# A change to a kernel

A Trainium2 kernel in Tile. Each change is traced through the code before it is run; then its result is given, and at the end why.

## The inputs

From the reference program:

~~~python
D_MODEL = 1024
BATCH = 1
SEQ = 1024
DEPTH = 1
DEC_BATCH = 1
DEC_SEQ = 512
PAST_LEN = 128
GRID_W = 64
N_HEADS = 8
HEAD_DIM = 64
D_ATT = N_HEADS * HEAD_DIM
NA_KH = 8
NA_KW = 16
BAND_W = 2 * NA_KW
N_COL_BLOCKS = GRID_W // NA_KW
SSM_GROUP = 16
D_SSM = 512
N_GROUPS = D_SSM // SSM_GROUP
STATE_P = 64
DT_MIN = 1e-3
DT_MAX = 1e-1
D_FF = 2816
CONV_W = 3
D_IN = 3 * D_ATT + D_SSM + 2 * D_MODEL
EPS = 1e-6
NEG_BIG = -1e30
kernel_name = 'hybrid_natten_s5_encoder'
_drawn_inputs = setup_inputs
def setup_inputs(seed: int = 0) -> dict:
    key = jax.random.key(seed)
    ks = jax.random.split(key, 32)
    f32 = jnp.float32
    def nrm(k, shape, scale):
        return jax.random.normal(k, shape, f32) * scale
    n = jnp.arange(STATE_P, dtype=f32)
    return {
        'x_prompt': nrm(ks[0], (BATCH, SEQ, D_MODEL), 1.0),
        'x_sample': nrm(ks[1], (DEC_BATCH, DEC_SEQ, D_MODEL), 1.0),
        'g_mix_pre': 1.0 + nrm(ks[2], (DEPTH, D_MODEL), 0.05),
        'g_mix_post': 1.0 + nrm(ks[3], (DEPTH, D_MODEL), 0.05),
        'w_in': nrm(ks[4], (DEPTH, D_MODEL, D_IN), D_MODEL ** -0.5),
        'attn_rpb': nrm(ks[5], (DEPTH, N_HEADS, 2 * NA_KH - 1, 2 * NA_KW - 1), 0.02),
        'ssm_lam_re': -0.5 + nrm(ks[6], (DEPTH, 2, N_GROUPS, STATE_P), 0.01),
        'ssm_lam_im': math.pi * n + nrm(ks[7], (DEPTH, 2, N_GROUPS, STATE_P), 0.01),
        'ssm_log_dt': jax.random.uniform(ks[8], (DEPTH, 2, N_GROUPS), f32,
                                         minval=math.log(DT_MIN), maxval=math.log(DT_MAX)),
        'ssm_b_re': nrm(ks[9], (DEPTH, 2, N_GROUPS, STATE_P, SSM_GROUP), (2 * SSM_GROUP) ** -0.5),
        'ssm_b_im': nrm(ks[10], (DEPTH, 2, N_GROUPS, STATE_P, SSM_GROUP), (2 * SSM_GROUP) ** -0.5),
        'ssm_c_re': nrm(ks[11], (DEPTH, 2, N_GROUPS, SSM_GROUP, STATE_P), (2 * STATE_P) ** -0.5),
        'ssm_c_im': nrm(ks[12], (DEPTH, 2, N_GROUPS, SSM_GROUP, STATE_P), (2 * STATE_P) ** -0.5),
        'ssm_d': nrm(ks[13], (DEPTH, D_SSM), 1.0),
        'w_glu': nrm(ks[14], (DEPTH, D_SSM, D_SSM), D_SSM ** -0.5),
        'b_glu': nrm(ks[15], (DEPTH, D_SSM), 0.01),
        'w_branch_att': nrm(ks[16], (DEPTH, D_ATT, D_MODEL), D_ATT ** -0.5),
        'w_branch_ssm': nrm(ks[17], (DEPTH, D_SSM, D_MODEL), D_SSM ** -0.5),
        'w_out': nrm(ks[18], (DEPTH, D_MODEL, D_MODEL), D_MODEL ** -0.5),
        'g_ffn_pre': 1.0 + nrm(ks[19], (DEPTH, D_MODEL), 0.05),
        'g_ffn_post': 1.0 + nrm(ks[20], (DEPTH, D_MODEL), 0.05),
        'w_up': nrm(ks[21], (DEPTH, D_MODEL, 2 * D_FF), D_MODEL ** -0.5),
        'conv_w': nrm(ks[22], (DEPTH, CONV_W, 2 * D_FF), CONV_W ** -0.5),
        'conv_b': nrm(ks[23], (DEPTH, 2 * D_FF), 0.01),
        'w_down': nrm(ks[24], (DEPTH, D_FF, D_MODEL), D_FF ** -0.5),
    }
def setup_inputs(seed=0):
    import zlib
    import numpy as np
    out = dict(_drawn_inputs(seed))
    spreads = {}
    factors = {'attn_rpb': 8.0,
     'ssm_lam_re': 64.0,
     'b_glu': 8.0,
     'conv_b': 6.993,
     'ssm_b_re': 3.331,
     'ssm_b_im': 3.328,
     'ssm_c_re': 3.317,
     'ssm_c_im': 3.298}
    for name, (base, spread) in spreads.items():
        noise = np.random.default_rng([zlib.crc32(name.encode()), seed]).standard_normal(out[name].shape)
        drawn = base * np.exp(spread * noise) if base else spread * noise
        out[name] = __import__('jax').numpy.asarray(drawn.astype(out[name].dtype))
    for name, factor in factors.items():
        out[name] = (out[name] * factor).astype(out[name].dtype)
    return out
~~~

## The kernel

This version passes the check below. Parts that the changes do not touch are left out, as marked.

~~~python
import math
from contextlib import ExitStack
import concourse.bass as bass
import concourse.tile as tile
from concourse import mybir
from concourse.masks import make_identity
from concourse._compat import with_exitstack
F32 = mybir.dt.float32
F32R = mybir.dt.float32r
I32 = mybir.dt.int32
AF = mybir.ActivationFunctionType
ALU = mybir.AluOpType
# ... lines 13 to 16 left out
KT = DM // P
# ... lines 18 to 25 left out
Q = 8
# ... lines 27 to 29 left out
SEQS = (("p", 1024), ("s", 512))
C_P = 1024 // Q
C_S = 512 // Q
CC = C_P + C_S
# ... lines 34 to 36 left out
class Kern:
# ... lines 38 to 49 left out
    def pin(self, ins):
        return self.tc.keep_in_program_order(ins)
    def nm(self, s):
        self.uid += 1
        return f"{s}_{self.uid}"
# ... lines 55 to 59 left out
        mm(ps, lhsT=lh, rhs=rh, start=start, stop=False, **kw)
        mm(ps, lhsT=lh, rhs=rl, start=False, stop=False, **kw)
        mm(ps, lhsT=ll, rhs=rh, start=False, stop=stop, **kw)
# ... lines 63 to 73 left out
    def split_w(self, r):
# ... lines 75 to 78 left out
        self.loeng.tensor_tensor(lo, raw, hi.bitcast(F32), op=ALU.subtract)
# ... lines 80 to 82 left out
    def split(self, hi, lo, src):
        self.nc.scalar.copy(hi, src)
        self.nc.vector.tensor_tensor(lo, src, hi.bitcast(F32), op=ALU.subtract)
# ... lines 86 to 129 left out
    def rstd(self, pool, ss, n):
# ... lines 131 to 138 left out
        for _ in range(3):
# ... lines 140 to 175 left out
    def put(self, hi, lo, pt, g):
        self.nc.scalar.activation(hi, pt, AF.Copy, scale=g)
        self.nc.vector.scalar_tensor_tensor(lo, pt, g, hi.bitcast(F32), op0=ALU.mult, op1=ALU.subtract)
    def scaled(self, o, ps, r):
        self.nc.vector.tensor_tensor(o, ps, r, op=ALU.mult)
# ... lines 181 to 184 left out
        ps = [[self.bank(banks[i][h]) for i in range(2)] for h in range(2)]
# ... lines 186 to 230 left out
    def push(self, ft, h, nblk, evac, done=None):
        self.jobs.append([ft, h, nblk, evac, done, None, None])
# ... lines 233 to 240 left out
    def _steps(self):
        while self.jobs:
# ... lines 243 to 246 left out
            ft, (hh, hl), nblk, evac, done, (wh, wl), _ = j
            for b in range(nblk):
# ... lines 249 to 251 left out
                for k in range(KT):
                    self.mm3(ps, wh[:, k, :], wl[:, k, :], hh[k][:, sl], hl[k][:, sl], k == 0, k == KT - 1)
                    if k == KT - 1:
                        evac(b, ps)
                        if b == nblk - 1:
                            if done is not None:
                                done()
                            self.jobs.pop(0)
                    yield
    def fill(self, n=1):
        for _ in range(n):
# ... lines 263 to 268 left out
    def left(self):
        return sum(KT * j[2] for j in self.jobs)
# ... lines 271 to 276 left out
    def u_proj(self, pool, si, h):
        nc = self.nc
        nblk = SEQS[si][1] // 512
        C = SEQS[si][1] // Q
        c0 = 0 if si == 0 else C_P
        for j in range(4):
            us = pool.tile([P, 512], F32, tag="go", name=self.nm("us"), bufs=self.gob).rearrange("p (s c) -> p s c", s=Q)
            def ev(b, ps, us=us, c=slice(0, 512)):
                o = us[:, :, c.start // Q : c.stop // Q].rearrange("p s c -> p c s")
                self.scaled(o, *(x[:, c].rearrange("p (c s) -> p c s", s=Q) for x in (ps, self.rb)))
            def done(us=us, j=j):
                self.store_u(us, j, c0, C)
            self.push(FT_U + j, h, nblk, ev, done)
    def cexp(self, pool, a, b, w):
# ... lines 291 to 300 left out
        v.tensor_scalar(k, k, MG, None, op0=ALU.subtract)
# ... lines 302 to 307 left out
        v.tensor_scalar(t, t, MG, -2.0, op0=ALU.subtract, op1=ALU.mult)
# ... lines 309 to 326 left out
    def exp_acc(self, pool, out, x, w):
# ... lines 328 to 335 left out
        v.tensor_scalar(n, n, MG, None, op0=ALU.subtract)
# ... lines 337 to 348 left out
    def cmul(self, eng, pool, o_re, o_im, a_re, a_im, b_re, b_im, shape, conj=False):
# ... lines 350 to 352 left out
        eng.tensor_tensor(o_re, o_re, t1, op=ALU.add if conj else ALU.subtract)
# ... lines 354 to 356 left out
        eng.tensor_tensor(o_im, o_im, t2, op=ALU.subtract if conj else ALU.add)
    def ssm_params(self, pp, tp):
# ... lines 359 to 362 left out
        self.PwW = pp.tile([P, Q, 2, G], F32, tag="PwW", name="PwW")
# ... lines 364 to 367 left out
        if True:
# ... lines 369 to 442 left out
            v.tensor_scalar(m1, L[:, 1, 0], 1.0, None, op0=ALU.subtract)
# ... lines 444 to 449 left out
            v.tensor_tensor(fi, fi, t, op=ALU.subtract)
# ... lines 451 to 453 left out
    def load_u(self, pool, q, n=8, bufs=2):
        U = pool.tile([P, n, CC], F32, tag="U", name=self.nm("U"), bufs=bufs)
        for s in range(Q):
            self.nc.sync.dma_start(out=U[s * HC : (s + 1) * HC], in_=self.uD[q * n : (q + 1) * n, :, s].rearrange("g h c -> h g c"))
        return U
    def ssm_w(self, wpool, bi):
# ... lines 460 to 462 left out
        Wt = wpool.tile([P, 2, GB, Q, HC], F32, tag="Wt", name=self.nm("Wt"), bufs=1)
        sh = [P, GB, Q, HC]
# ... lines 465 to 480 left out
    def ssm_z(self, U, gg, bank):
# ... lines 482 to 485 left out
        for ri in range(2):
            nc.tensor.matmul(pz[:, ri * 256 : ri * 256 + CC], lhsT=W[:, gg % 2, ri], rhs=U[:, gg % 8], start=True, stop=True)
# ... lines 488 to 492 left out
    def ssm_scan(self, sp):
# ... lines 494 to 496 left out
        for k in range(1, C_P):
# ... lines 498 to 501 left out
            ops = []
            for c, gs in parts:
# ... lines 504 to 507 left out
                ops.append((m, t, prev, Z[:, c + k, :, gs], self.A4[:, :, :, gs]))
            for m, t, prev, cur, a4 in ops:
                v.tensor_tensor(m, prev, a4, op=ALU.mult)
            for m, t, prev, cur, a4 in ops:
                v.tensor_tensor(t, m[:, :, 0], m[:, :, 1], op=ALU.add)
            for m, t, prev, cur, a4 in ops:
                v.tensor_tensor(cur, cur, t, op=ALU.add)
            yield
    def ssm_e(self, yp, bi, bank):
        nc = self.nc
        GB = 4
        if bi == 0:
            self.BkT = [yp.tile([P, 2, GB, 48], F32, tag=f"Bk{i}", name=f"Bk{i}", bufs=1) for i in range(1)]
# ... lines 521 to 523 left out
        E = yp.tile([P, 2, GB, 10, HC], F32, tag="E", name=self.nm("E"), bufs=1)
# ... lines 525 to 528 left out
        self.cmul(nc.gpsimd, yp, E[:, 0], E[:, 1], cm[0], cm[1], pw[0], pw[1], sh[1:], conj=True)
# ... lines 530 to 534 left out
        yield
        Y = yp.tile([HC, GB, 15, HC], F32, tag="Ystr", name=self.nm("Ystr"), bufs=1)
# ... lines 537 to 548 left out
        for q in range(2):
            yv = Y[:, q::2]
            f0, b0 = 64 * q, 64 * q + 32
            nc.scalar.copy(yv[:, :, 7:15], pxv[f0 : f0 + HC, :, 0:8])
# ... lines 553 to 555 left out
        for s in range(Q):
            nc.sync.dma_start(out=self.tD[HC * s : HC * (s + 1), gs], in_=Y[:, :, 7 - s : 15 - s].rearrange("p g j h -> p g (j h)"))
        yield
    def ssm_y_init(self, yp):
        nc = self.nc
        self.Sx = []
        for i in range(2):
            S = yp.tile([P, 2, 4, CC], F32, tag=f"Sx{i}", name=f"Sx{i}", bufs=1)
# ... lines 564 to 569 left out
    def ssm_t(self, yp, q):
        Tm = yp.tile([P, 8, P], F32, tag="Tm", name=self.nm("Tm"), bufs=2)
        self.nc.sync.dma_start(out=Tm, in_=self.tD[:, q * 8 : (q + 1) * 8])
        return Tm
    def load_e(self, yp, bi):
        E = yp.tile([P, 2, 4, P], F32, tag="E2", name=self.nm("E2"), bufs=2)
        self.nc.sync.dma_start(out=E, in_=self.eD[:, :, 4 * bi : 4 * bi + 4].rearrange("r p g f -> p r g f"))
        return E
    def ssm_y(self, yp, bi, U, Tm, E, banks):
        nc = self.nc
        GB = 4
        Z = self.Z
        gs = slice(bi * GB, (bi + 1) * GB)
        S = self.Sx[bi % 2]
        for lo, C in ((0, C_P), (C_P, C_S)):
            z = Z[:, lo : lo + C - 1, :, gs].rearrange("p c r g -> p r g c")
            nc.scalar.copy(S[0:64, :, :, lo + 1 : lo + C], z[0:64])
            nc.vector.tensor_copy(S[64:128, :, :, lo : lo + C - 1], z[64:128, :, :, ::-1])
        if bi % 2 == 0:
            self.ys = self.ysp.tile([P, 8, CC], F32, tag="ys", name=self.nm("ys"), bufs=2)
        ys = self.ys
        yield
        for h in range(GB // 2):
            py = self.bank(banks[h % len(banks)])
            for g2 in range(2):
                g = 2 * h + g2
                gu = (bi * GB + g) % 8
                o = py[:, g2 * 256 : g2 * 256 + CC]
                m = nc.tensor.matmul(o, lhsT=Tm[:, gu], rhs=U[:, gu], start=True, stop=False)
                if g2 == 0:
                    self.pin(m)
                for ri in range(2):
                    nc.tensor.matmul(o, lhsT=E[:, ri, g], rhs=S[:, ri, g], start=False, stop=(ri == 1))
            y0 = (bi % 2) * GB + 2 * h
            nc.vector.tensor_copy(ys[:, y0 : y0 + 2], py.rearrange("p (g c) -> p g c", g=2)[:, :, 0:CC])
            yield
        if bi % 2 == 1:
            for t in range(Q):
                nc.gpsimd.dma_start(
                    out=self.yD[(bi - 1) * GB : (bi + 1) * GB, :, t, :].rearrange("g h c -> h g c"),
                    in_=ys[HC * t : HC * (t + 1)],
                )
    def bias_tables(self, bp):
# ... lines 613 to 617 left out
        nc.scalar.mul(z, z, -1.0)
# ... lines 619 to 630 left out
        for rg, c0, c1, base, k in ((0, 0, 12, -3, 1), (0, 8, 12, 10, -1), (1, 0, 4, -7, 1), (1, 0, 12, 14, -1)):
            w = rm[:, rg, c0:c1]
            nc.gpsimd.affine_select(out=w, in_=w, pattern=[[k, c1 - c0]], base=base + k * c0, channel_multiplier=k, compare_op=ALU.is_ge, fill=NEG)
        nc.gpsimd.dma_start(out=self.rmD, in_=rm.rearrange("p g k -> p (g k)"))
    def bias_init(self, bp):
        nc = self.nc
        sel = nc.gpsimd.affine_select
        NR = KH + 4
        bm = bp.tile([P, 3, NKC], F32, tag="bm", name="bm", bufs=1)
        rm = bp.tile([P, 2, NR], F32, tag="rmb", name="rmb", bufs=1)
        nc.sync.dma_start(out=rm, in_=bass.AP(self.rmD.tensor, self.rmD.offset, [[0, 16], [2 * NR, 8], [1, 2 * NR]]))
        nc.gpsimd.memset(bm, 0.0)
        for t, (lo, c1, hi) in enumerate(((-56, 16, 183), (-120, 0, 247), (-184, 0, 311))):
            w = bm[:, t, 0:16] if t == 2 else bm[:, t]
            sel(out=w, in_=w, pattern=[[8, w.shape[-1]]], base=lo, channel_multiplier=1, compare_op=ALU.is_ge, fill=NEG)
            w = bm[:, t, c1:NKC]
            sel(out=w, in_=w, pattern=[[-8, NKC - c1]], base=hi - 8 * c1, channel_multiplier=-1, compare_op=ALU.is_ge, fill=NEG)
        self.mask = {}
        for t in range(3):
            self.mask[1, 0, t] = bm[:, t].unsqueeze(1).to_broadcast([P, KH, NKC])
            for rg in range(2):
                m = bp.tile([P, NR, NKC], F32, tag=f"bm{rg}{t}", name=f"bm{rg}{t}", bufs=1)
                nc.gpsimd.tensor_tensor(
                    m, bm[:, t].unsqueeze(1).to_broadcast([P, NR, NKC]),
                    rm[:, rg].unsqueeze(2).to_broadcast([P, NR, NKC]), op=ALU.add,
                )
                self.mask[0, rg, t] = m
        self.braw = {}
    def nkr(self, si):
        return KH if si else KH + 4
    def bias_load(self, bp, si, hp, rg):
        n = self.nkr(si)
        for j in range(2):
            t = bp.tile([P, KH + 4, 48], F32, tag=f"br{j}", name=self.nm("br"), bufs=2)
            src = self.rpD[2 * hp + j, :, 4 - 4 * rg : 4 - 4 * rg + n, :]
            self.nc.sync.dma_start(
                out=t[:, 0:n].rearrange("p d c -> p (d c)"),
                in_=bass.AP(src.tensor, src.offset, [[23 * 48, 16], [48, 8], [1, n * 48]]),
            )
            self.braw[j, hp, si, rg] = t
    def bias_table(self, bp, si, hp, rg, j, t):
        n = self.nkr(si)
        tb = bp.tile([P, KH + 4, NKC], F32, tag=f"tb{j}", name=self.nm("tb"), bufs=3)
        b = self.braw[j, hp, si, rg][:, 0:n]
        self.nc.vector.tensor_tensor(tb[:, 0:n], b[:, :, 16 - 8 * t : 48 - 8 * t], self.mask[si, rg, t], op=ALU.add)
        return tb
    def unit(self, ap, hp, si, first=False):
        nc = self.nc
        N = SEQS[si][1]
        t0 = 0 if si == 0 else 1024
        nblk = N // 512
        qs = [self.qset[(self.qi + b) % len(self.qset)] for b in range(nblk)]
        self.qi += nblk
        kh = ap.tile([P, N], F32R, tag="kh", name=self.nm("kh"))
        kl = ap.tile([P, N], F32R, tag="kl", name=self.nm("kl"))
        V = ap.tile([P, 4, 4, P], F32, tag="V", name=self.nm("V"))
        def raw(ft, b):
            x = ap.tile([P, 512], F32, tag="raw", name=self.nm("raw"), bufs=3)
            nc.sync.dma_start(out=x, in_=self.pD[ft + hp, :, t0 + b * 512 : t0 + (b + 1) * 512])
            return x
        def qstep(b):
# ... lines 692 to 701 stand in the diff
            x = raw(FT_K, b)
            s = slice(b * 512, (b + 1) * 512)
            if first:
                nc.scalar.copy(kh[:, s], x)
            else:
                nc.gpsimd.tensor_copy(kh[:, s], x)
            eng = nc.vector if first else nc.gpsimd
            eng.tensor_tensor(kl[:, s], x, kh[:, s].bitcast(F32), op=ALU.subtract)
        vB = {}
        def vband(b, n):
            if n == 0:
                vB[b] = raw(FT_V, b), ap.tile([P, 4, 256], F32, tag="vB", name=self.nm("vB"), bufs=1)
            x, y = vB[b]
            o = y[:, n].rearrange("p (r c) -> p r c", c=NKC)
            x = x.rearrange("p (r c) -> p r c", c=GW)[:, :, BAND[n] : BAND[n] + NKC]
            if first:
                nc.scalar.copy(o, x)
            else:
                nc.gpsimd.tensor_copy(o, x)
        def vstep(g):
            pt = self.bank(self.tbanks[self.rr % len(self.tbanks)])
            self.rr += 1
            for n in range(4):
                nc.tensor.transpose(pt[:, n * P : (n + 1) * P], vB[g // 2][1][:, n, (g % 2) * P : (g % 2 + 1) * P], self.ident)
            nc.scalar.copy(V[:, g].rearrange("p i f -> p (i f)"), pt)
        tasks = [lambda b=b: kstep(b) for b in range(nblk)] + [lambda: qstep(0)]
        for b in range(nblk):
            tasks += [lambda b=b, n=n: (vband(b, n), vband(b, n + 1)) for n in (0, 2)]
            tasks += [lambda g=g: vstep(g) for g in (2 * b, 2 * b + 1)]
        tasks += [lambda b=b: qstep(b) for b in range(1, nblk)]
        return (qs, kh, kl, V), tasks
    def attention(self, ap, tbp, units):
        nc = self.nc
        S, T = {}, {}
        po = {}
        blocks = [(u, rg) for u, (si, _) in enumerate(units) for rg in range(SEQS[si][1] // 512)]
        seq = [(b, n) for b in range(len(blocks)) for n in range(4)]
        ops, tbs = {}, {}
        def score(b, n):
            u, rg = blocks[b]
            si = units[u][0]
            qs, kh, kl, V = ops[u]
            nr = self.nkr(si)
            qh, ql = qs[rg]
            pq = [self.bank(i) for i in self.AB[0][2 * ((4 * b + n) % (len(self.AB[0]) // 2)) :][:2]]
            nk = nr * NKC
            def o(j):
                return pq[j][:, 0:nk].rearrange("p (r c) -> p r c", c=NKC)
            def k(x, j):
                x = x.rearrange("p (r c) -> p r c", c=GW)
                return x[64 * j : 64 * j + 64, 4 * rg : 4 * rg + nr, BAND[n] : BAND[n] + NKC]
            for i, (x, y) in enumerate(((qh, kh), (qh, kl), (ql, kh))):
                for j in range(2):
                    m = nc.tensor.matmul(o(j), lhsT=x[64 * j : 64 * j + 64, n].rearrange("p q r -> p (q r)"), rhs=k(y, j), start=i == 0, stop=i == 2)
                    if i + j:
                        self.pin(m)
            sc = ap.tile([P, 2, 3 * P], F32, tag="sc", name=self.nm("sc"), bufs=3)
            mx = ap.tile([P, 3, 2], F32, tag="mx", name=self.nm("mx"), bufs=4)
            for j in range(2):
                x = sc[:, j, 0:nk]
                nc.vector.tensor_tensor_reduce(
                    out=x, in0=pq[j][:, 0:nk], in1=tbs[b, (n + 1) // 2, j][:, 0:nr].rearrange("p r c -> p (r c)"),
                    scale=1.0, scalar=3.0e38, op0=ALU.add, op1=ALU.min, accum_out=mx[:, 0, j : j + 1],
                )
                nc.scalar.activation(x, x, AF.Exp, bias=mx[:, 0, j : j + 1], scale=-1.0, accum_out=mx[:, 1, j : j + 1])
            nc.vector.reciprocal(mx[:, 2], mx[:, 1])
            for j in range(2):
                x = sc[:, j, 0:nk]
                nc.vector.tensor_scalar(x, x, mx[:, 2, j : j + 1], None, op0=ALU.mult)
            S[b, n] = sc
        def transp(b, n):
            sc = S.pop((b, n))
            nk = self.nkr(units[blocks[b][0]][0]) * NKC
            pT = self.aq.tile([P, 2, 3 * P], F32, tag="pT", name=self.nm("pT"), bufs=3)
            for j in range(2):
                pt = self.bank(self.AB[1][j])
                for i in range(nk // P):
                    nc.tensor.transpose(pt[:, i * P : (i + 1) * P], sc[:, j, i * P : (i + 1) * P], self.ident)
                nc.scalar.copy(pT[:, j, 0:nk], pt[:, 0:nk])
            T[b, n] = pT
        def value(b, n):
            u, rg = blocks[b]
            si, hp = units[u]
            V = ops[u][3]
            pT = T.pop((b, n))
            ng = self.nkr(si) // 4
            if n == 0:
                self.ab += 1
                po[0] = self.bank(self.AB[2][self.ab % len(self.AB[2])])
            o = po[0]
            for i in range(ng):
                for j in range(2):
                    nc.tensor.matmul(
                        o[64 * j : 64 * j + 64, n * P : (n + 1) * P],
                        lhsT=V[:, rg + i, n, 64 * j : 64 * j + 64],
                        rhs=pT[:, j, i * P : (i + 1) * P],
                        start=(i == 0),
                        stop=(i == ng - 1),
                    )
            if n == 3:
                ao = self.aq.tile([P, 512], F32, tag="ao", name=self.nm("ao"), bufs=1)
                nc.scalar.copy(ao.rearrange("p (r n q) -> p n q r", r=8, n=4), o.rearrange("p (n q r) -> p n q r", n=4, r=8)[:, :, ::-1, ::-1])
                t0 = (0 if si == 0 else 1024) + rg * 512
                nc.scalar.dma_start(out=self.aD[hp, :, t0 : t0 + 512], in_=ao)
        def load(b):
            u, rg = blocks[b]
            self.bias_load(tbp, *units[u], rg)
        def tables(b, t):
            u, rg = blocks[b]
            for j in range(2):
                tbs[b, t, j] = self.bias_table(tbp, *units[u], rg, j, t)
        def prep(u):
            si, hp = units[u]
            ops[u], t = self.unit(ap, hp, si, si == 1)
            return t
        self.ab = 0
# ... lines 818 to 824 stand in the diff
        for i in range(len(seq) + 3):
            if i < len(seq):
                b, n = seq[i]
                u, rg = blocks[b]
                last = b + 1 == len(blocks) or blocks[b + 1][0] != u
                if n == 0 and rg == 0 and u + 1 < len(units):
# ... lines 831 to 841 stand in the diff
                    tasks.pop(0)()
            if 0 <= i - 2 < len(seq):
                transp(*seq[i - 2])
            if 0 <= i - 3:
                value(*seq[i - 3])
            yield
    def stash(self, gp, h, fts):
        nc = self.nc
        for ft in fts:
            gos = []
            def ev(b, ps, ft=ft, gos=gos, c=slice(0, 512)):
                if c.start == 0:
                    gos.append(gp.tile([P, 512], F32, tag="go", name=self.nm("go"), bufs=self.gob))
                go = gos[-1]
                if self.rb is None:
                    nc.scalar.copy(go, ps)
                else:
                    self.scaled(go[:, c], ps[:, c], self.rb[:, c])
                if c.stop == 512:
                    nc.scalar.dma_start(out=self.pD[ft, :, 1024:1536], in_=go)
            self.push(ft, h, 1, ev)
    def prep_y(self, pp, t0, n=2):
        nc = self.nc
        T4 = [P, 4, 512]
        y1 = pp.tile(T4, F32, tag="y1", name=self.nm("y1"), bufs=1)
        yh = pp.tile(T4, F32R, tag="yh", name=self.nm("yh"), bufs=1)
        yl = pp.tile(T4, F32R, tag="yl", name=self.nm("yl"), bufs=1)
        c0 = t0 // Q
        for f0 in range(0, 4, n):
            yr = pp.tile([P, n, Q, 64], F32, tag="yr", name=self.nm("yr"), bufs=1)
# ... lines 872 to 886 stand in the diff
        T4 = [P, 4, 512]
        ah = pp.tile(T4, F32R, tag="ah", name=self.nm("ah"), bufs=1)
        al = pp.tile(T4, F32R, tag="al", name=self.nm("al"), bufs=1)
        for f in range(4):
            ar = pp.tile([P, 512], F32, tag="ar", name=self.nm("ar"), bufs=1)
            nc.sync.dma_start(out=ar, in_=self.aD[f, :, t0 : t0 + 512])
            self.split(ah[:, f], al[:, f], ar)
        return ah, al
    def glu_w(self, f2):
        wg = self.a["w_glu"][0].rearrange("(k p) f -> p k f", p=P)
        return self.load_w([wg[:, :, f2 * 256 : (f2 + 1) * 256]], [4, 256])
    def glu(self, pp, y, ws=None):
        nc, a = self.nc, self.a
        T4 = [P, 4, 512]
        y1, yh, yl = y
        zh = pp.tile(T4, F32R, tag="zh", name=self.nm("zh"), bufs=1)
        zl = pp.tile(T4, F32R, tag="zl", name=self.nm("zl"), bufs=1)
        for f2 in range(2):
            wh, wl = ws[f2] if ws else self.glu_w(f2)
            for ff in range(2):
                f = 2 * f2 + ff
                ps = self.bank(f)
                for k in range(4):
                    self.mm3(ps, wh[:, k, ff * P : (ff + 1) * P], wl[:, k, ff * P : (ff + 1) * P], yh[:, k], yl[:, k], k == 0, k == 3)
                sg = pp.tile([P, 512], F32, tag="m", name=self.nm("sg"), bufs=2)
                nc.scalar.activation(sg, ps, AF.Sigmoid, bias=self.bglu[:, f : f + 1])
                nc.vector.tensor_tensor(sg, sg, y1[:, f], op=ALU.mult)
                self.split(zh[:, f], zl[:, f], sg)
        return zh, zl
    def phase2(self, pm, pc, pp, z, att, t0, xsrc, mid=None, nxt=None):
        nc, a = self.nc, self.a
        zh, zl = z
        ah, al = att
        mh, ml = [], []
        wba = a["w_branch_att"][0].rearrange("(k p) f -> p k f", p=P)
        wbs = a["w_branch_ssm"][0].rearrange("(k p) f -> p k f", p=P)
        for j in range(8):
            s = slice(j * P, (j + 1) * P)
            wh, wl = self.load_w([wba[:, :, s], wbs[:, :, s]], [8, P])
            gt = pp.tile([P, 2, 512], F32, tag="gt", name=self.nm("gt"), bufs=2)
            nc.sync.dma_start(out=gt, in_=self.pD[FT_G + j :: 8, :, t0 : t0 + 512].rearrange("a p t -> p a t"))
            nc.scalar.activation(gt, gt, AF.Sigmoid)
            pa, pb = self.bank((2 * j + 4) % 6), self.bank((2 * j + 5) % 6)
            for k in range(4):
                self.mm3(pa, wh[:, k], wl[:, k], ah[:, k], al[:, k], k == 0, k == 3)
            for k in range(4):
                self.mm3(pb, wh[:, 4 + k], wl[:, 4 + k], zh[:, k], zl[:, k], k == 0, k == 3)
            nc.vector.tensor_tensor(gt[:, 0], pa, gt[:, 0], op=ALU.mult)
            nc.vector.tensor_tensor(gt[:, 1], pb, gt[:, 1], op=ALU.mult)
            m = pp.tile([P, 512], F32, tag="m", name=self.nm("m"), bufs=2)
            nc.gpsimd.tensor_tensor(m, gt[:, 0], gt[:, 1], op=ALU.add)
            h = pm.tile([P, 512], F32R, tag=f"mh{j}", name=self.nm("mh"), bufs=1)
            l = pm.tile([P, 512], F32R, tag=f"ml{j}", name=self.nm("ml"), bufs=1)
            self.split(h, l, m)
            mh.append(h)
            ml.append(l)
            if mid is not None and j in mid:
                mid[j]()
        r = nxt() if nxt is not None else None
        self.rowout(pc, mh, ml, 8, a["w_out"][0], xsrc, self.x1D[t0 : t0 + 512, :], self.gpost[0])
        return r
    def rowout(self, pp, hs, ls, nk, w, xsrc, dst, gp, lhs=None, bufs=(2, 2), tail=2):
        nc = self.nc
        ps = {}
        mm = nc.tensor.matmul
        late = []
        for k in range(nk):
            h, l = lhs(k) if lhs is not None else (hs[k], ls[k])
            wh, wl = self.load_w([w[k * P : (k + 1) * P, :]], [DM])
            late.append((k, h, l, wh, wl))
            if k == 0 or nk - tail <= k < nk - 1:
                continue
            for t in range(4):
                ts = slice(t * P, (t + 1) * P)
                for n in range(2):
                    for kk, h, l, wh, wl in late:
# ... lines 963 to 968 left out
            late = []
# ... lines 970 to 989 left out
    def so_block(self, pool, so, b, xs, banks, gc, hook=None, nb=1):
# ... lines 991 to 993 left out
        for f in range(4):
# ... lines 995 to 1000 left out
            else:
# ... lines 1002 to 1007 left out
                v.tensor_tensor(t[1], t[0], t[1], op=ALU.subtract)
                v.scalar_tensor_tensor(t[2], pb, gb, t[1], op0=ALU.mult, op1=ALU.subtract)
                v.scalar_tensor_tensor(t[3], pb, gb, t[0], op0=ALU.mult, op1=ALU.subtract)
                pl.tensor_tensor(t[4], t[4], t[2], op=ALU.subtract)
                self.split(*so["t1"][f], t[1])
                self.split(*so["t2"][f], t[2])
                self.put(*so["b22"][f], pb, gb)
                self.split(*so["t3"][f], t[3])
                if f in (0, 1, 2):
                    nc.scalar.copy(so["t4"][f][0], t[4])
                    pl.tensor_tensor(so["t4"][f][1], t[4], so["t4"][f][0].bitcast(F32), op=ALU.subtract)
                else:
                    self.split(*so["t4"][f], t[4])
            if hook is not None:
                hook(f)
    def so_gen(self, pool, so, b, rows, gc):
# ... lines 1024 to 1027 left out
        yield
        for f in range(4):
# ... lines 1030 to 1032 left out
            if b == 0:
                self.put(*so["b11"][f], pa, ga)
                self.put(*so["b21"][f], pb, gb)
                yield
# ... lines 1037 to 1041 left out
            pl.tensor_tensor(t1, t0, h1, op=ALU.subtract)
            pl.tensor_tensor(t1, t1, l1, op=ALU.subtract)
            v.scalar_tensor_tensor(t2, pb, gb, t1, op0=ALU.mult, op1=ALU.subtract)
            self.split(*so["t1"][f], t1)
            v.scalar_tensor_tensor(t0, pb, gb, t0, op0=ALU.mult, op1=ALU.subtract)
            self.put(*so["b22"][f], pb, gb)
            self.split(*so["t2"][f], t2)
            pl.tensor_tensor(t2, h2, t2, op=ALU.subtract)
            pl.tensor_tensor(t2, t2, l2, op=ALU.add)
            self.split(*so["t3"][f], t0)
            self.split(*so["t4"][f], t2)
            yield
    def up_w(self, pool, f, half, bufs):
# ... lines 1055 to 1059 left out
        self.split(hi, lo, raw)
# ... lines 1061 to 1066 left out
    def up_plain(self, wp, tp, hS, first, hook, bufs):
        nc = self.nc
        for f in range(NFF):
# ... lines 1070 to 1079 left out
            nc.scalar.activation(ts[0], ts[0], AF.Gelu_apprx_tanh)
# ... lines 1081 to 1083 left out
    def acc(self, ps, w, ops, start):
        H = KT // 2
        for k in range(H):
            self.mm3(ps, w[0][:, k], w[1][:, k], ops[k][0], ops[k][1], start and k == 0, k == H - 1, skip_group_check=not start)
    def up_wino(self, wqa, wqb, cc, tp, so, W0):
# ... lines 1089 to 1092 left out
        for f in range(NFF):
# ... lines 1094 to 1122 left out
            act.activation(ts[0], ts[0], AF.Gelu_apprx_tanh)
            v.tensor_tensor(ts[0], ts[0], ts[1], op=ALU.mult)
            nc.gpsimd.dma_start(out=self.fD[f, :, 0:1024], in_=ts[0])
    def down_block(self, pc, p0, p1, t0, dst, first, last):
        def pool(k):
            return (p0, 2) if first and k < 2 else (p1, self.DB)
        def lhs(k):
# ... lines 1130 to 1134 left out
            self.split(h, l, x)
            self.wp, self.WB = pl, (n, n, n)
            return h, l
        self.rowout(pc, None, None, NFF, self.a["w_down"][0], self.x1D[t0 : t0 + 512, :], dst, self.gpost[1], lhs=lhs, tail=4 if last else 2)
    def wino_sum(self, wq, raws, eng):
# ... lines 1140 to 1142 left out
        eng.tensor_tensor(s12[:, 1], s12[:, 0], raws[0][:, 0:H], op=ALU.subtract)
# ... lines 1144 to 1151 left out
    def wino_split(self, wq, src, shape, tag, bufs=1):
        hi = wq.tile([P] + shape, F32R, tag=tag + "h", name=self.nm(tag + "h"), bufs=bufs)
        lo = wq.tile([P] + shape, F32R, tag=tag + "l", name=self.nm(tag + "l"), bufs=bufs)
        self.split(hi, lo, src)
# ... lines 1156 to 1160 left out
    def wino_w(self, wq, src, nraw, na, first=None, wqb=None, eng=None, wa=None):
# ... lines 1162 to 1167 left out
        else:
            raws, s12, ops = first
# ... lines 1170 to 1172 left out
        pl.tensor_tensor(s34[:, 0], a11, a21, op=ALU.subtract)
        pl.tensor_tensor(s34[:, 1], a12, s12[:, 1], op=ALU.subtract)
        if first is None:
            ops = self.wino_split(wa or wq, raws[0], [KT, P], "wa", na)
# ... lines 1177 to 1179 left out
        return {
            "a11": [x[:, 0:H] for x in ops or ()], "a12": [x[:, H:KT] for x in ops or ()], "a22": w22,
# ... lines 1182 to 1184 left out
    def prod(self, w, ops, n=512):
        ps = self.bank(self.pb % self.npb)[:, 0:n]
        self.pb += 1
        H = KT // 2
        for k in range(H):
            self.mm3(ps, w[0][:, k], w[1][:, k], ops[k][0], ops[k][1], k == 0, k == H - 1)
        return ps
    def wino_in(self, wq, tp, so, ft, pre=None, chunked=False, st=None):
# ... lines 1193 to 1203 left out
        def view(x, b):
            if not chunked:
                return x[:, b * 512 : (b + 1) * 512]
            return x.rearrange("p (s c) -> p c s", s=Q)[:, b * 64 : (b + 1) * 64]
        def pv(ps):
            return ps.rearrange("p (c s) -> p c s", s=Q) if chunked else ps
        a0, a1, b0, b1 = view(ca, 0), view(ca, 1), view(cb, 0), view(cb, 1)
        add = ALU.add
        ps = pv(pre[0] if pre else self.prod(W["a11"], so["b11"]))
        nc.scalar.copy(a0, ps)
        ps = pv(self.prod(W["s2"], so["t2"]))
        v.tensor_tensor(a1, a0, ps, op=add)
        ps = pv(pre[1] if pre else self.prod(W["a12"], so["b21"]))
        v.tensor_tensor(a0, a0, ps, op=add)
        ps = pv(self.prod(W["s3"], so["t3"]))
        v.tensor_tensor(b1, a1, ps, op=add)
        ps = pv(self.prod(W["a22"], so["t4"]))
        v.tensor_tensor(b0, b1, ps, op=add)
        ps = pv(self.prod(W["s1"], so["t1"]))
        v.tensor_tensor(a1, a1, ps, op=add)
        v.tensor_tensor(b1, b1, ps, op=add)
        ps = pv(self.prod(W["s4"], so["b22"]))
        v.tensor_tensor(a1, a1, ps, op=add)
        st = st or nc.sync
        for x, f in ((cb, ft + 1), (ca, ft)):
            if chunked:
                self.store_u(x.rearrange("p (s c) -> p s c", s=Q), f - FT_U, 0, C_P)
            else:
                st.dma_start(out=self.pD[f, :, 0:1024], in_=x)
    def run(self):
# ... lines 1234 to 1242 left out
        self.ps = ctx.enter_context(tc.tile_pool(name="ps", bufs=1, space=PSUM))
        dp = ctx.enter_context(tc.tile_pool(name="dp", bufs=1, space=DRAM))
        self.uD = dp.tile([G, HC, Q, CC], F32, name="uD")
        self.tD = dp.tile([P, G, P], F32, name="tD")
        self.yD = dp.tile([G, HC, Q, CC], F32, name="yD")
# ... lines 1248 to 1261 left out
        def pool(name, side=L, **kw):
            return tc.alloc_tile_pool(name=name, bufs=kw.pop("bufs", 1), side=side, reuse_waits="tile", **kw)
# ... lines 1264 to 1289 left out
        def hook(f):
            self.fill(F1)
            for k in (2 * f, 2 * f + 1):
                x = npa.tile([P, 512], F32, tag="go", name=self.nm("hr"), bufs=self.GB0)
# ... lines 1294 to 1298 left out
        def hook2(f):
            self.fill(F2)
            if f == 2:
                wa.extend(self.load_w([a["w_in"][0][:, FT_U * P : (FT_U + 1) * P].rearrange("(k p) f -> p k f", p=P)], [KT, P]))
# ... lines 1303 to 1319 left out
        for i, ft in enumerate(fts):
            if i == 15:
# ... lines 1322 to 1326 left out
                U = [self.load_u(zp, 0, bufs=1)]
# ... lines 1328 to 1346 left out
                    eg = self.ssm_e(xe, i - 6, 6 + i % 2)
                    next(eg)
        self.npb = 8
        sopT.release()
        sopB.release()
        up = pool("up")
        Zp = pool("Zp")
        self.Z = Zp.tile([P, CC, 2, G], F32, tag="Z", name="Z")
        self.gob = 3
        hSp = pool("hS1")
        hS = self.alloc_h(hSp, 512, "hs1")
        gp = pool("gp")
        rb = gp.tile([P, 512], F32, tag="rb", name="rb1")
        nc.sync.dma_start(out=rb, in_=self.rD)
        def reload(f):
            x = gp.tile([P, 512], F32, tag="go", name=self.nm("hr"), bufs=3)
            nc.sync.dma_start(out=x, in_=self.hD[f])
            nc.gpsimd.tensor_tensor(x, x, rb, op=ALU.mult)
            nc.scalar.copy(hS[0][f], x)
            nc.gpsimd.tensor_tensor(hS[1][f], x, hS[0][f].bitcast(F32), op=ALU.subtract)
        rest = list(range(FT_V + self.NV0, FT_V + 4)) + list(range(FT_K, FT_K + 4)) + list(range(FT_Q, FT_Q + 4))
        self.stash(gp, hS, rest + list(range(FT_G, FT_G + 16)))
        for gg in range(G):
            if gg % 2 == 0 and gg // 2 and gg // 2 + 3 < 16:
                self.load_z(Wp, gg // 2 + 3)
            if gg == 24:
                with tc.issue_after(self.lz.ins):
                    self.bias_tables(gp)
            if gg in (0, 4, 10):
                U.append(self.load_u(up, len(U)))
            self.ssm_z(U[gg // 8], gg, 3 + gg % 5)
            if gg % 2 == 1 and gg // 2 < KT:
                with tc.issue_after(self.lz.ins):
                    reload(gg // 2)
            if gg >= 2 * KT:
                self.fill(self.FZ)
        n0, nf = self.left(), 0
        for i, _ in enumerate(self.ssm_scan(Zp)):
            if i < self.NSC:
                w = n0 * (i + 1) // self.NSC
                self.fill(w - nf)
                nf = w
            if i == self.NSC:
                self.drain()
                self.wp.release()
                Wp.release()
                zp.release()
                tp.release()
                wq.release()
                gp.release()
                hSp.release()
                ap = pool("attp", R, bufs=2)
                aq = pool("attq", R)
                self.aq = aq
                self.qset = []
                self.qi = 0
                for i in range(3):
                    self.qset.append([(aq if i else ap).tile([P, 4, 16, 8], F32R, tag=f"q{n}{i}", name=f"q{n}{i}", bufs=1) for n in "hl"])
                tbp = pool("tbp", R)
# ... lines 1406 to 1413 stand in the diff
                yb = [4, 5, 6, 7, 0, 1, 2, 3]
                Tm, E2 = {2: self.ssm_t(yp, 2)}, {4: self.load_e(yp, 4)}
                Tm[3] = self.ssm_t(yp, 3)
                self.ssm_y_init(yp)
        self.loeng = nc.vector
        def ysteps():
            for q in (2, 3, 0, 1):
                for b in (2 * q, 2 * q + 1):
                    e = E2.pop(b)
# ... lines 1423 to 1429 stand in the diff
        y = ysteps()
        ny = 0
        for i in range(30):
            while ny < min(24, self.Y0 + (24 - self.Y0) * (i + 1) / self.NY):
                next(y, 0)
                ny += 1
            next(att)
        for _ in y:
            pass
        self.ysp.release()
        yp.release()
# ... lines 1441 to 1447 stand in the diff
            next(att)
        self.consts_late(cl, clm)
        self.wp = pool("wp2")
        prey = pool("prey")
        self.WB = (2, 2, 2)
        for i, _ in enumerate(att):
# ... lines 1454 to 1459 stand in the diff
        prey2 = pool("prey2", R)
        zs = pool("zs", R)
        z = self.glu(zs, py, ws)
        prey.release()
        pm = pool("p2m")
        pc = pool("p2c")
        pre = pool("pre2")
        zq = pool("zq")
        p2 = pool("p2")
        self.wx = pool("wx")
        pa = self.prep_a(pre, 1024)
        self.NXB = 4
        def early(t0):
            def go():
                self.py = self.prep_y(prey2, t0)
            return go
        H2 = {}
        def nxt(t0):
            def go():
                z = self.glu(zq, self.py)
                r = z, self.prep_a(pre, t0)
                if t0:
                    prey2.release()
                    H2["p"] = pool("h2", R)
                    H2["h"] = self.alloc_h(H2["p"], 512, "h2")
                    H2["n"] = pool("np2", R)
                    H2["x"] = self.load_x(H2["n"], [self.x1D[1024 + i * P : 1024 + (i + 1) * P, :] for i in range(4)], 4)
                    self.norm_x(H2["n"], H2["x"], True)
                return r
            return go
        def build(fs):
            def go():
                for f in fs:
                    pt = self.norm_t(H2["x"], f, 6 + f % 2)
                    self.put(H2["h"][0][f], H2["h"][1][f], pt, self.g2[:, f : f + 1])
            return go
        def enter():
            H2["n"].release()
            self.wx.release()
            self.wx = None
            for t in (p2, zq, pre):
                t.release()
            H2["w"] = pool("upw", R)
            H2["first"] = [self.up_w(H2["w"], 0, i, 2) for i in range(2)]
        z, pa = self.phase2(pm, pc, p2, z, pa, 1024, xs[1], mid={self.MIDJ: early(0)}, nxt=nxt(0))
        zs.release()
        zs = None
        z, pa = self.phase2(pm, pc, p2, z, pa, 0, xs[0][0:512], mid={self.MIDJ: early(512)}, nxt=nxt(512))
        self.phase2(pm, pc, p2, z, pa, 512, xs[0][512:1024], mid={j: build((2 * j, 2 * j + 1)) for j in range(4)}, nxt=enter)
        pc.release()
        pm.release()
        self.wp.release()
        clm.release()
        sop = pool("so2")
        so = self.alloc_so(sop, ("b11", "b21", "b22") + TN)
        tpl = pool("tpl", R)
        np3 = pool("np3", R)
        self.pb = 0
        def gens():
            for b in range(2):
                yield from self.so_gen(np3, so, b, [self.x1D[b * 512 + i * P : b * 512 + (i + 1) * P, :] for i in range(4)], self.g2)
# ... lines 1521 to 1559 left out
def kernel(**inputs):
    import numpy as np
    import concourse.bacc as bacc
    from concourse.bass_utils import run_bass_kernel_spmd
# ... lines 1564 to 1574 left out
    return tuple(r.results[0][f"out_{name}"] for name, _ in _OUTS)
~~~

## The check

Each version is built for the chip and then run in the instruction-level simulator with its race detector on. The run must end, and the outputs must be finite and agree with the reference within bounds. A version can fail by a data race, a semaphore race, a deadlock, NaN or inf, wrong values, a read of memory that it has not written, or a refusal by the build. The simulator fills memory that was never written with NaN and refuses most reads of bytes that still belong to an earlier tile. Tile gives a tile its slot at its first write; tiles of one tag take their slots in the order in which the code first writes them, while other ready work may be reordered; a deadlock over slots is found when the kernel is built. The race detector takes semaphore waits and drains, with what follows from them, as order. Queue order serves between TensorE's matmuls and transposes, except in the row-tile case below; on another engine it does not order a compute instruction's write after an earlier compute instruction's read, whatever the distance. It also counts as data races, when nothing orders them, two engines on one PSUM bank and 32-partition quadrant, reads included; two matmuls from different row tiles of one tiling mode into one bank and quadrant; and two Pool instructions in which different Q7 cores both read or both write the same 16 partitions, the cores being counted from each operand's start partition. A wait on an engine's compute instruction covers its earlier compute instructions. Most reads of SBUF or PSUM bytes last written under another tensor's name are refused, padding included.

## Change 1, to the kernel above

~~~diff
--- before.py
+++ after.py
@@ -692,10 +692,11 @@
             pr = raw(FT_Q, b).rearrange("p (r n q) -> p n q r", r=8, n=4)[:, :, ::-1, ::-1]
             qh, ql = qs[b]
             y = ap.tile([P, 4, 16, 8], F32, tag="qy", name=self.nm("qy"), bufs=1)
-            nc.scalar.mul(y, pr, -0.125)
             if first:
+                nc.scalar.mul(y, pr, -0.125)
                 nc.scalar.copy(qh, y)
             else:
+                nc.gpsimd.tensor_scalar(y, pr, -0.125, None, op0=ALU.mult)
                 nc.gpsimd.tensor_copy(qh, y)
             nc.vector.tensor_tensor(ql, y, qh.bitcast(F32), op=ALU.subtract)
         def kstep(b):
@@ -818,7 +819,6 @@
         load(0)
         for t in prep(0):
             t()
-        load(1)
         tables(0, 0)
         yield
         tasks = []
@@ -831,11 +831,11 @@
                     tasks = prep(u + 1)
                 score(b, n)
                 if n == 0:
+                    if b + 1 < len(blocks):
+                        load(b + 1)
                     tables(b, 1)
                 elif n == 1:
                     tables(b, 2)
-                    if b + 2 < len(blocks):
-                        load(b + 2)
                 elif n == 3 and b + 1 < len(blocks):
                     tables(b + 1, 0)
                 for _ in range(-(-len(tasks) // (4 - n if last else 8 - n))):
@@ -872,15 +872,17 @@
             for f in range(n):
                 nc.sync.dma_start(out=yr[:, f], in_=self.yD.rearrange("g h t c -> (g h) t c")[(f0 + f) * P : (f0 + f + 1) * P, :, c0 : c0 + 64])
             y = y1[:, f0 : f0 + n]
-            g = nc.scalar.activation(y.rearrange("p f (c t) -> p f c t", t=Q), yr.rearrange("p f t c -> p f c t"), AF.Gelu_apprx_tanh)
             if n == 4:
-                self.pin(g)
-            if n == 4:
-                for f in range(4):
-                    nc.gpsimd.tensor_copy(yh[:, f], y[:, f])
-                    nc.gpsimd.tensor_tensor(yl[:, f], y[:, f], yh[:, f].bitcast(F32), op=ALU.subtract)
-            else:
-                self.split(yh[:, f0 : f0 + n], yl[:, f0 : f0 + n], y)
+                def go(yr=yr):
+                    for f in range(4):
+                        x = y1[:, f].rearrange("p (c t) -> p c t", t=Q)
+                        self.pin(nc.scalar.activation(x, yr[:, f].rearrange("p t c -> p c t"), AF.Gelu_apprx_tanh))
+                        nc.gpsimd.tensor_copy(yh[:, f], y1[:, f])
+                        nc.vector.tensor_tensor(yl[:, f], y1[:, f], yh[:, f].bitcast(F32), op=ALU.subtract)
+                    return y1, yh, yl
+                return go
+            nc.scalar.activation(y.rearrange("p f (c t) -> p f c t", t=Q), yr.rearrange("p f t c -> p f c t"), AF.Gelu_apprx_tanh)
+            self.split(yh[:, f0 : f0 + n], yl[:, f0 : f0 + n], y)
         return y1, yh, yl
     def prep_a(self, pp, t0):
         nc = self.nc
@@ -1406,8 +1408,8 @@
                 self.bias_init(tbp)
                 yp = pool("ssmy")
                 self.ysp = pool("ssmys")
-                self.AB = ([0, 1], [2, 3], [6])
-                self.tbanks = [5]
+                self.AB = ([0, 1, 2, 3], [4, 5], [6])
+                self.tbanks = [4, 5]
                 units = [(1, hp) for hp in range(NPAIR)] + [(0, hp) for hp in range(NPAIR)]
                 att = self.attention(ap, tbp, units)
                 next(att)
@@ -1423,7 +1425,7 @@
                     nb = yb[yb.index(b) + 1 :][:1]
                     if nb:
                         E2[nb[0]] = self.load_e(yp, nb[0])
-                    yield from self.ssm_y(yp, b, U[q], Tm[q], e, [4, 7])
+                    yield from self.ssm_y(yp, b, U[q], Tm[q], e, [7])
                 if q >= 2:
                     U[q - 2] = self.load_u(up, q - 2)
                     Tm[q - 2] = self.ssm_t(yp, q - 2)
@@ -1441,7 +1443,6 @@
         Zp.release()
         up.release()
         self.AB = ([0, 1, 2, 3], [4, 5], [6, 7])
-        self.tbanks = [4, 5]
         cl = pool("cl")
         clm = pool("clm")
         for i in range(2):
@@ -1454,6 +1455,8 @@
             if i == 10:
                 py = self.prep_y(prey, 1024, 4)
                 ws = [self.glu_w(f2) for f2 in range(2)]
+            if i == 15:
+                py = py()
         tbp.release()
         aq.release()
         ap.release()
~~~

### Trace

1. The hunks in order.
- qstep: the scale into `y` (tag qy, bufs=1) moves from ScalarE to Pool when `first` is false.
- attention start: `load(1)` is removed.
- attention loop: `load(b + 1)` comes at n == 0; `load(b + 2)` at n == 1 goes. Tags br0 and br1, bufs=2.
- prep_y: the n == 4 case now returns a closure `go` with four pinned Gelu calls; yl moves from Pool to VectorE.
- run: the early AB becomes banks 0-3 for scores, 4 and 5 for transposes, 6 for values; tbanks is [4, 5].
- ysteps: ssm_y gets [7] instead of [4, 7].
- The later `self.tbanks = [4, 5]` is removed; AB keeps [6, 7] for values.
- The last loop calls `py = py()` at i == 15.

2. qstep: is the new operand legal? `pr` is a raw SBUF tile viewed as p n q r, shape [128, 4, 16, 8], steps 16, -1 and -64 elements. That is a partition dim and three free dims, and dim 0 still walks the partitions. `y` is [P, 4, 16, 8] in SBUF. No PSUM is involved, so Pool may do it, and multiplying by -0.125 is exact in fp32. `nc.gpsimd.tensor_copy(qh, y)` then reads it on Pool, from partition 0, so each Q7 core reads what it wrote. Legal.

3. qstep: can the next Pool write of `y` overtake an older reader? Units 0-3 have si == 1, so `first` is true there and ScalarE writes y; units 4-7 use Pool, two blocks each. The old readers of the slot are the Pool `tensor_copy(qh, y)` and the VectorE subtraction into ql. The subtraction reads qh, so it waits for the copy. The next write of y must wait for the subtraction, a reader on another engine. The chain copy, subtraction, new write is therefore made of waits, and Pool queue order is not needed. At the switch from unit 3 to unit 4, the ScalarE copy into qh is followed by the same VectorE reader. Raw slots (bufs=3) now wait on Pool for Q, as kstep already has them do for K. Ordered.

4. bias loads: is each table built after its load? Four sample units with one block and four prompt units with two give 12 blocks.
- Start: load(0), then tables(0, 0).
- b=0: n=0 does load(1), tables(0, 1); n=1 does tables(0, 2); n=3 does tables(1, 0).
- b=5: n=0 does load(6) and then tables(5, 1), whose load came at b=4, n=0.
- b=11: 12 < 12 is false, so there is no load; tables(11, 1) and (11, 2) read the load from b=10.
Every `self.braw[j, hp, si, rg]` key exists before its lookup.

5. Slots of br0 and br1: load(b+1) takes the slot of b-1, the tiles being numbered by block. The last reader of b-1 is tables(b-1, 2), in code at n=1 of block b-1, before the load. Apart from its inputs, written earlier, that table waits for a tb slot (bufs=3 per j), freed by a score written still earlier. The sync queue thus never stops on something that follows in code, and no cycle forms.

6. Banks of the scores: `2 * ((4 * b + n) % 2)` gives 0, 1 for even n and 2, 3 for odd n. Row tile 64j goes to `pq[j]`: j=0 writes banks 0 and 2, j=1 writes 1 and 3, so two row tiles never meet in one bank. A bank returns only after `tensor_tensor_reduce` has read it: seq 0 and seq 2 on banks 0, 1 are separated by that VectorE read. Banks 3-7 were used by ssm_z, whose printed calls precede the scan, and `self.drain()` precedes the new AB. The banks of the drained jobs stand in left-out lines, but bank tiles carry slot waits.

7. Banks 4 and 5 shared by vstep and transp: does one wait on a later one? In each trip the code runs score, tables, tasks (vstep among them), then transp. A vstep fills bank 4 or 5 with four transposes, and one ScalarE copy frees it. transp fills both, with one copy each. A vstep waits for vB, made by copies from raw loads; these come earlier in the task list. vB has bufs=1, and vband for b=1 follows both vsteps of b=0. With tiles of a tag first written in code order, every wait points back. The two users are full-height transposes, so no row-tile case arises.

8. Bank 7 for ssm_y: h=0 and h=1 both take it. The h=1 start matmul is pinned and waits for `tensor_copy(ys[...], py...)` of h=0, which waits for four E matmuls on S, written before the first yield. Could the pin on h=1 strand something? The E matmuls of h=0 precede it and are free to go. Within one bank, g2=1 has start=True after g2=0; that clears bits, not data, and the g2=0 group has ended in code. The diff leaves these lines alone, and both groups write one tile in one bank, whose PE order Tile's dependencies hold. Bank 4 no longer has ssm_y as a user, bank 6 belongs to values alone, and 7 joins the values only at the later AB, after `for _ in y`.

9. Does i == 15 occur? Attention yields once before its loop and then len(seq) + 3 = 51 times, 52 in all. Taken: one at setup, 30 in the first loop, 2 in `for i in range(2)`. 19 are left, i = 0 to 18. So i == 10 binds `py` to the closure and i == 15 turns it into the tuple before `self.glu(zs, py, ws)`.

10. prep_y closure: with n=4 there is one trip, f0=0. The four DMAs into yr are issued at i == 10; `go(yr=yr)` is returned inside the loop. y1[:, f] is 512 wide, seen as 64 by 8; yr[:, f] is [P, 8, 64], turned to c, t, also 64 by 8. All of yr is written: f = 0..3, Q steps, 64 columns. yh[:, f] is written by Pool from y1 before VectorE reads it for yl. y1, yh and yl come from tiles created at i == 10 and first written at 15; prey lives until after glu. Both VectorE inputs start at partition 0. The default n=2 calls from `early` fall through to the unchanged Gelu and `split` and still return a tuple.

11. Pins on ScalarE: each Gelu reads only yr, and none depends on the Pool copies in between, so keeping the four in order cannot block. yr waits for the yD stores, which end with the ysteps loop before prey exists.

12. Weighing: no buffer grows in the printed lines, and no fault was met. The riskiest new access is the Pool write of `y` in its single slot. The VectorE `ql` subtraction closes it, as it waits on the Pool copy and the next write waits on it. Next comes sharing banks 4 and 5, closed by the single ScalarE copy per fill. The forecast is a pass, with the remaining doubt in left-out bank code.

Verdict before the run: it passes the check (chance of passing: 87 in 100).

### Result

The version deadlocked.

~~~text
DeadlockException: Deadlock detected!
Tile br_1670_7395 (needed by I-7396, InstDMACopy from kernel.py::666) is waiting for a slot of tag 'br0' of pool 'tbp' (bufs=2); all of that tag's slots are held by br_1557_6938, br_1619_7189.
Tile br_1671_7397 (needed by I-7398, InstDMACopy from kernel.py::666) is waiting for a slot of tag 'br1' of pool 'tbp' (bufs=2); all of that tag's slots are held by br_1558_6940, br_1620_7191.
Tile tb_1621_7193 (needed by I-7194, InstTensorTensor from kernel.py::675) is waiting for a slot of tag 'tb0' of pool 'tbp' (bufs=3); all of that tag's slots are held by tb_1559_6942, tb_1573_6998, tb_1601_7125.
Tile tb_1622_7195 (needed by I-7196, InstTensorTensor from kernel.py::675) is waiting for a slot of tag 'tb1' of pool 'tbp' (bufs=3); all of that tag's slots are held by tb_1560_6944, tb_1574_7000, tb_1602_7127.
Tile b4_1579_7016 (needed by I-7017, InstMatmult from kernel.py::780) is waiting for a slot of tag 'b4' of pool 'ps' (bufs=1); all of that tag's slots are held by b4_1577_7009.
Tile V_1552_6920 (needed by I-7014, InstTensorCopy from kernel.py::727) is waiting for a slot of tag 'V' of pool 'attp' (bufs=2); all of that tag's slots are held by V_1447_6512, V_1501_6726.
Tile sc_1587_7062 (needed by I-7064, InstCustomDveAnt from kernel.py::763) is waiting for a slot of tag 'sc' of pool 'attp' (bufs=3); all of that tag's slots are held by sc_1540_6877, sc_1555_6929, sc_1571_6989.
Tile b0_1615_7172 (needed by I-7174, InstMatmult from kernel.py::756) is waiting for a slot of tag 'b0' of pool 'ps' (bufs=1); all of that tag's slots are held by b0_1585_7054.
Tile b2_1628_7218 (needed by I-7220, InstMatmult from kernel.py::756) is waiting for a slot of tag 'b2' of pool 'ps' (bufs=1); all of that tag's slots are held by b2_1597_7108.
Tile b5_1594_7089 (needed by I-7090, InstMatmult from kernel.py::780) is waiting for a slot of tag 'b5' of pool 'ps' (bufs=1); all of that tag's slots are held by b5_1589_7071.
[cut]
~~~

## Trying a fix

Step 7 is wrong: a V slot makes one wait point forward. Line 727 is the `vstep` copy; I-7014 needs V_1552, while V_1447 and V_1501 hold both slots. The uid order places V_1552 in the preparation of unit 4, with twelve tasks at three per trip. At n == 1 the third task is `vstep(0)`, which fills b4_1577. Its copy needs the older V, last read by `value(b-1, 3)`. That needs `transp(b-1, 3)`, coded after the tasks of the same trip, whose b4_1579 waits for b4_1577: a cycle. The new `self.AB` with `self.tbanks = [4, 5]` set it off; before, the banks were disjoint. The other lines shown back up behind it, and the message is cut. A repair must write this transpose before the vstep; no bank is spare, so moving the tasks after `transp` and `value` is smallest and serves every unit.

~~~diff
--- before.py
+++ after.py
@@ -839,10 +839,11 @@
                 elif n == 3 and b + 1 < len(blocks):
                     tables(b + 1, 0)
-                for _ in range(-(-len(tasks) // (4 - n if last else 8 - n))):
-                    tasks.pop(0)()
             if 0 <= i - 2 < len(seq):
                 transp(*seq[i - 2])
             if 0 <= i - 3:
                 value(*seq[i - 3])
+            if i < len(seq):
+                for _ in range(-(-len(tasks) // (4 - n if last else 8 - n))):
+                    tasks.pop(0)()
             yield
     def stash(self, gp, h, fts):
~~~

At n == 1 `transp(b-1, 3)` now takes banks 4 and 5 before `vstep(0)`. One forward wait remains: the V copy waits for `value(b-1, 3)` in the next trip, but that has its pT and bank 6 already and is not pinned, so it can run ahead. Two-block units reach their first vstep at n == 2, after the last value. All tasks still finish before the next unit's score. No space is added; the doubt is a hidden second fault. Chance of passing: 85 in 100.

The patched version passed the check.

The run confirms that nothing else stops the build and that the outputs agree, in the simulator only, since the patched version was not run on a chip. The patch cures the fault: `transp(b-1, 3)` is written before `vstep(0)`, and the shared banks stay. "A repair must write this transpose before the vstep" is too strict: a third V slot, or `[4, 4]` for the early transposes beside `[5]` for `vstep`, would also break this cycle, the first at a cost in space and the second at a cost in overlap; neither was tried. It gives up writing a trip's tasks ahead of its transpose and value, in every trip, though one transition needed it. "before, the banks were disjoint" holds for the early banks alone; the later ones already shared 4 and 5.

## Why change 1 failed

The deciding rule is in the check's text: tiles of one tag are first written in the order in which the code writes them. So the scheduler could not let the transpose overtake `vstep` on a shared bank, although the transpose alone could make progress. Before the change the early phase was protected by `self.tbanks = [5]` beside `[2, 3]`: `vstep` could hold its bank and wait for V while the transposes went on.

On a chip. The build stops while the instructions are being ordered, so no program exists and nothing reaches a chip.

The trace in hindsight. Step 7 went wrong. It saw the right pair, "A vstep fills bank 4 or 5 with four transposes, and one ScalarE copy frees it", then closed with "every wait points back". It checked vB and the raw loads but never the copy's destination: `V = ap.tile([P, 4, 4, P], F32, tag="V", ...)` in `attp`, `pool("attp", R, bufs=2)`.

The tasks were never dealt out by hand. With 6 tasks over one block (2, 2, 1, 1) or 12 over two blocks (2, 2, 2, ...), the first `vstep` falls at the third trip, after the needed `transp`. Only 12 over one block, from unit 3 to unit 4, brings it to the second.

Step 12's "closed by the single ScalarE copy per fill" repeats the error. The counts in steps 4 and 9 hold.

To carry over. When two producers are moved onto the same PSUM banks, follow the evacuating copy to its destination slot and check that this slot's release does not need the other producer's later fill of the bank. Deal out the task list for each pairing of unit lengths, the transition included.
